# A change to a kernel

A Trainium2 kernel in raw Bass for eight cores. Each change is traced through the code before it is run; then its result is given, and at the end why.

## The inputs

From the reference program:

~~~python
D_MODEL = 1024
BATCH = 8
SEQ = 2048
DEPTH = 1
N_MEM = 256
CONV_DIM = 512
CONV_WIDTH = 31
N_HEADS = 8
N_KV_HEADS = 2
HEAD_DIM = 64
WINDOW = 128
BLOCK = 128
N_MEM_HEADS = 4
MEM_HEAD_DIM = 128
N_BUCKETS = 32
MAX_DISTANCE = 128
N_BRANCHES = 3
D_FF = int(math.ceil(8 * D_MODEL / 3 / 256)) * 256
DEEPNORM_ALPHA = (2 * DEPTH) ** 0.25
DEEPNORM_BETA = (8 * DEPTH) ** -0.25
LN_EPS = 1e-5
NEG_INF = -1e30
ATTN_Q_DIM = N_HEADS * HEAD_DIM
KV_DIM = N_KV_HEADS * HEAD_DIM
MEM_DIM = N_MEM_HEADS * MEM_HEAD_DIM
IN_WIDTHS = (2 * CONV_DIM, ATTN_Q_DIM, KV_DIM, KV_DIM, MEM_DIM, N_BRANCHES * D_MODEL)
IN_DIM = sum(IN_WIDTHS)
kernel_name = "hybrid_conv_window_gqa_memory_encoder"
def setup_inputs(seed: int = 0) -> dict:
    key = jax.random.key(seed)
    ks = jax.random.split(key, 24)
    f32 = jnp.float32
    L = DEPTH
    def nrm(k, shape, scale):
        return jax.random.normal(k, shape, f32) * scale
    beta = DEEPNORM_BETA
    return {
        "x": nrm(ks[0], (BATCH, SEQ, D_MODEL), 1.0),
        "mem": nrm(ks[1], (BATCH, N_MEM, D_MODEL), 1.0),
        "rel_bias": nrm(ks[2], (N_BUCKETS, N_HEADS), 0.5),
        "w_in": nrm(ks[3], (L, D_MODEL, IN_DIM), D_MODEL ** -0.5),
        "b_gate": nrm(ks[4], (L, N_BRANCHES * D_MODEL), 0.1),
        "conv_dw_w": nrm(ks[5], (L, CONV_WIDTH, CONV_DIM), CONV_WIDTH ** -0.5),
        "conv_dw_b": nrm(ks[6], (L, CONV_DIM), 0.02),
        "conv_ln_g": 1.0 + nrm(ks[7], (L, CONV_DIM), 0.02),
        "conv_ln_b": nrm(ks[8], (L, CONV_DIM), 0.02),
        "w_conv_out": nrm(ks[9], (L, CONV_DIM, D_MODEL), beta * CONV_DIM ** -0.5),
        "attn_sink": nrm(ks[10], (L, N_HEADS), 0.5),
        "w_attn_out": nrm(ks[11], (L, ATTN_Q_DIM, D_MODEL), beta * ATTN_Q_DIM ** -0.5),
        "w_mem_kv": nrm(ks[12], (L, D_MODEL, 2 * MEM_DIM), D_MODEL ** -0.5),
        "w_mem_out": nrm(ks[13], (L, MEM_DIM, D_MODEL), beta * MEM_DIM ** -0.5),
        "w_o": nrm(ks[14], (L, D_MODEL, D_MODEL), beta * D_MODEL ** -0.5),
        "ln1_g": 1.0 + nrm(ks[15], (L, D_MODEL), 0.02),
        "ln1_b": nrm(ks[16], (L, D_MODEL), 0.02),
        "w_ffn_in": nrm(ks[17], (L, D_MODEL, 2 * D_FF), D_MODEL ** -0.5),
        "w_ffn_out": nrm(ks[18], (L, D_FF, D_MODEL), beta * D_FF ** -0.5),
        "ln2_g": 1.0 + nrm(ks[19], (L, D_MODEL), 0.02),
        "ln2_b": nrm(ks[20], (L, D_MODEL), 0.02),
    }
~~~

## The kernel

This version passes the check below. Parts that the changes do not touch are left out, as marked.

~~~python
import math
import numpy as np
import concourse.bass as bass
import concourse.mybir as mybir
from concourse.bass_utils import run_bass_kernel_spmd
F32 = mybir.dt.float32
BF16 = mybir.dt.bfloat16
ALU = mybir.AluOpType
AF = mybir.ActivationFunctionType
D = 1024
T = 2048
NMEM = 256
# ... lines 13 to 29 left out
class Eng:
    def __init__(self, nc, eng, name, plan):
        self.nc, self.eng, self.name = nc, eng, name
# ... lines 33 to 39 left out
    def wait(self, deps):
        for tok in _flat(deps):
            if tok[0] == "E":
                _, src, v = tok
# ... lines 44 to 48 left out
                if self.plan is not None:
                    self.eng.wait_ge(src.sem, src.vmap[v])
            else:
# ... lines 52 to 55 left out
                self.eng.wait_ge(sem, val)
                self.seen[k] = val
    def run(self, fn, deps=(), inc=True):
        self.wait(deps)
        ins = fn()
        if inc:
            self.v += 1
            if self.plan is None or self.v in self.plan[self.name]:
                ins.then_inc(self.sem, 1)
                self.real += 1
                self.vmap[self.v] = self.real
            return ("E", self, self.v)
        return None
# ... lines 69 to 85 left out
def _build(plan):
    nc = bass.Bass("TRN2", target_bir_lowering=False)
    def din(name, shape):
        return nc.dram_tensor(name, list(shape), F32, kind="ExternalInput").ap()
    x_d = din("x", [T, D])
# ... lines 91 to 105 left out
    w_out_d = din("w_out", [128, 4, 3, 4, 256])
    w_o_d = din("w_o", [128, 8, D])
    w_f1_d = din("w_f1", [22, 128, 4, 4, 128])
    w_f2_d = din("w_f2", [128, 22, D])
    ln1_d = din("ln1", [2, D])
    ln2_d = din("ln2", [2, D])
    out_d = nc.dram_tensor("out", [T, D], F32, kind="ExternalOutput").ap()
# ... lines 113 to 119 stand in the diff
    dve = Eng(nc, nc.vector, "dve", plan)
    pool = Eng(nc, nc.gpsimd, "pool", plan)
    sp = Eng(nc, nc.sync, "sp", plan)
    engines = [pe, act, dve, pool, sp]
    _slot_n = [0]
    def new_slot(name="s"):
        _slot_n[0] += 1
        return Slot(nc, f"{name}{_slot_n[0]}")
    def dma(e, out, in_, slot, deps=()):
        e.wait(deps)
        e.eng.dma_start(out=out, in_=in_).then_inc(slot.sem, 16)
        slot.count += 16
        return slot.tok()
    ARENA = nc.alloc_sbuf_tensor("arena", [128, int(203.75 * KB) // 2], BF16)
    def V(kb, shape, dt=BF16, p0=0):
        esz = 2 if dt == BF16 else 4
        n = 1
        for s in shape[1:]:
            n *= s
        off = int(round(kb * KB))
        a = ARENA[p0:p0 + shape[0], off // 2: off // 2 + (n * esz) // 2]
        if dt != BF16:
            a = a.bitcast(dt)
        if len(shape) >= 3:
            names = "abcdefg"[:len(shape) - 1]
            pat = "p (" + " ".join(names) + ") -> p " + " ".join(names)
            a = a.rearrange(pat, **{nm: shape[i + 1] for i, nm in enumerate(names[:-1])})
        return a
# ... lines 148 to 156 left out
    stt = nc.alloc_sbuf_tensor("stt", [128, 4, 4], F32)
    mvt = nc.alloc_sbuf_tensor("mvt", [128, 4, 4], F32)
    hsum = nc.alloc_sbuf_tensor("hsum", [128, 2, 16], F32)
# ... lines 160 to 164 left out
    ps = nc.alloc_psum_tensor("ps", [128, 8, 512], F32)
    psb = ps[:].bitcast(BF16)
    class Banks:
# ... lines 168 to 182 left out
        def alloc(self, n=1):
            if self.split:
                return self._take((self.pairs if n == 2 else self.singles).pop(0), n)
            if n == 2 and self.ptr % 2:
                self.ptr = (self.ptr + 1) % 8
            b = self.ptr
            self.ptr = (self.ptr + n) % 8
            return self._take(b, n)
        def release(self, b, tok, n=1):
            for i in range(n):
                self.free[b + i].append(tok)
                self.busy[b + i] = False
            if self.split:
                (self.pairs if n == 2 else self.singles).append(b)
# ... lines 197 to 199 left out
    banks = Banks()
    def bank2(b):
        return ps[:, b:b + 2, :].rearrange("p a b -> p (a b)")
    def mm(out, lhsT, rhs, start, stop, deps=(), inc=False, onto=False):
        return pe.run(lambda: nc.tensor.matmul(out, lhsT, rhs, start=start, stop=stop, skip_group_check=onto), deps, inc)
# ... lines 205 to 209 left out
    UW = T + 48
# ... lines 211 to 248 left out
    def load(out, in_, deps=(), e=None, name="ld"):
        return dma(e or pool, out, in_, new_slot(name), deps)
    t_glu, t_xt = {}, [[None] * 2 for _ in range(4)]
    def load_glu(c, half=None):
# ... lines 253 to 265 left out
    t_identf = pool.run(lambda: nc.gpsimd.affine_select(
        out=ident_f[:], in_=ident_f[:], pattern=[[-1, 128]], compare_op=ALU.not_equal,
        fill=1.0, base=0, channel_multiplier=1), [t_idz])
# ... lines 269 to 310 left out
    def group8(lhs, rhs, k, deps, out=None):
        b, dd = banks.alloc(1)
        for kc in range(8):
# ... lines 314 to 321 left out
        b, tk = group8(lambda kc: wglu[:, c, 1, kc, :], lambda kc: xT[:, k, kc, :], k, [t_glu[c, 1]])
# ... lines 323 to 330 left out
        b, tk = group8(lambda kc: wglu[:, c, 0, kc, :], lambda kc: xT[:, k, kc, :], k, [t_glu[c, 0]])
# ... lines 332 to 340 left out
        b, tk = group8(lambda kc: wq[:, kc, h * 128:(h + 1) * 128], lambda kc: xT[:, k, kc, :], k, [t_wq])
# ... lines 342 to 344 left out
        b, tk = group8(lambda kc: wkv[:, kc, 0:128], lambda kc: xT[:, k, kc, :], k, [t_wkv])
        t_k[k] = evac(kT[:, k * 512:(k + 1) * 512], ps[:, b, :], [tk])
        banks.release(b, t_k[k])
    def p_v(k):
        b, dd = banks.alloc(1)
# ... lines 350 to 357 left out
        b, tk = group8(lambda kc: wqm[:, kc, h * 128:(h + 1) * 128], lambda kc: xT[:, k, kc, :], k, [t_wqm])
# ... lines 359 to 362 left out
    def p_mk(h):
        b, dd = banks.alloc(1)
        for kc in range(8):
# ... lines 366 to 369 left out
    def p_mv(mc):
        b, dd = banks.alloc(1)
        for kc in range(8):
# ... lines 373 to 383 left out
        for _ in range(3):
# ... lines 385 to 390 left out
    def setup_bias():
        b, dd = banks.alloc(1)
# ... lines 393 to 404 left out
    def setup_rev():
        for kb in range(3):
            src = bass.AP(Brev.tensor, Brev[:, 0, kb * 128 + 127:kb * 128 + 128].offset,
# ... lines 408 to 430 left out
    def uq_issue(i):
        k, c = cunits[i]
        r3 = i % 3
        deps = [uq_free[r3], btab["st"], btab["cw"]] + [ud_tok[kk, c] for kk in range(max(k - 1, 0), min(k + 2, 4))]
        for r in range(4):
            lo = 32 + 512 * k - 15 + r
            src = bass.AP(u_d, c * UW + lo, [[4 * UW, 32], [32 * 4 * UW, 4], [1, 540]])
# ... lines 438 to 440 left out
    def conv_steps(k):
        steps = []
        S = {}
        def conv_c(c):
            i = 4 * k + c
            assert len(t_mv) == 2
            b, dd = banks.alloc(1)
            for jg in range(8):
                for j in range(4):
                    tk = mm(ps[32 * j:32 * j + 32, b, :], cw[:, c, j * 8 + jg, :], UQr[i % 3][:, j, 4 * jg:4 * jg + 512],
                            jg == 0, jg == 7, [dd, btab["cw"], uq_tok[i]] if jg == 0 and j == 0 else (),
                            inc=(jg == 7 and j == 3))
# ... lines 453 to 462 left out
        def stats():
            b, dd = banks.alloc(1)
# ... lines 465 to 475 left out
            t1 = dve.run(lambda: nc.vector.tensor_scalar(
                out=mv[:, 0:4], in0=ps[:, b, 0:4], scalar1=1.0 / 512, scalar2=None, op0=ALU.mult), [t_b, cst["sp"]])
            t2 = dve.run(lambda: nc.vector.tensor_scalar(
                out=ex, in0=ps[:, b, 4:8], scalar1=1.0 / 512, scalar2=LN_EPS, op0=ALU.mult, op1=ALU.add), [t_b])
            banks.release(b, t2)
            t3 = dve.run(lambda: nc.vector.tensor_tensor(out=tmp, in0=mv[:, 0:4], in1=mv[:, 0:4], op=ALU.mult), [t1])
            S["v"] = dve.run(lambda: nc.vector.tensor_tensor(out=ex, in0=ex, in1=tmp, op=ALU.subtract), [t2, t3])
        def split():
# ... lines 484 to 487 left out
            for i in range(3):
                o = sp3[:].rearrange("p b (s i) -> p i s b", s=2)[:, i]
                src = v if i == 0 else r
# ... lines 491 to 495 left out
        def tr():
            b, dd = banks.alloc(1)
# ... lines 498 to 503 left out
        def bcast():
            b, dd = banks.alloc(2)
# ... lines 506 to 551 left out
    def w_S(n, kb):
# ... lines 553 to 555 left out
        b, dd = banks.alloc(2)
# ... lines 557 to 566 left out
        def mult():
# ... lines 568 to 571 left out
    def w_V(n):
        res = wst["S", n]
        assert otm_free[n % 2] is not None
        b, dd = banks.alloc(2)
        for g in range(2):
            for h in range(4):
                for i, (kblk, rp, t_b) in enumerate(res):
                    tk = mm(ps[:, b + g, h * 128: h * 128 + 65], PTw[rp][:, g, h * 128:(h + 1) * 128],
                            vaug[:, kblk, g, :], i == 0, i == len(res) - 1,
                            [t_b, dd, t_v[kblk // 4], t_vones] if g + h == 0 else (),
                            inc=(g == 1 and h == 3 and i == len(res) - 1))
# ... lines 583 to 599 left out
    def w_T(n):
        b, dd = banks.alloc(1)
        r = n % 2
        t_o = wst.pop(("V", n))
        of = otm[r].rearrange("p a b c -> p (a b c)")
# ... lines 605 to 609 left out
        src = psb[:, b, 0:512].rearrange("p (a b) -> p a b", a=4)
        t_oT[n] = dve.run(lambda: nc.vector.tensor_copy(qT[:, :, n * 128:(n + 1) * 128], src), [t_tr])
        banks.release(b, t_oT[n])
    def w_steps(n):
        def s0():
            w_S(n, 0)
        def s1():
# ... lines 617 to 631 left out
    def m_S(u):
        tt, h = munits[u]
        r = u % 2
        b, dd = banks.alloc(2)
# ... lines 636 to 641 left out
    def m_V(u):
        tt, h = munits[u]
        r = u % 2
        t_e = mst.pop(("S", u))
        assert om_free[r] is not None
        b, dd = banks.alloc(2)
        for tbl in range(4):
            for mc in range(2):
                tk = mm(ps[:, b + tbl // 2, (tbl % 2) * 256:(tbl % 2) * 256 + 129],
                        PTm[r][:, mc, tbl * 128:(tbl + 1) * 128], vm129[:, mc, h, :], mc == 0, mc == 1,
                        [t_e, dd, t_mv[0], t_mv[1], t_vm1] if (tbl == 0 and mc == 0) else (), inc=(tbl == 3 and mc == 1))
        PTm_free[r] = [tk]
        dn = mdn[:, r, :]
        base = ps[:, b, 0:1].offset
        pstr = ps[:].ap[0][0]
        pst = ps[:, b:b + 2, :].tensor
        den = bass.AP(pst, base + 128, [[pstr, 128], [512, 2], [256, 2]])
        num = bass.AP(pst, base, [[pstr, 128], [512, 2], [256, 2], [1, 128]])
        t_rc = dve.run(lambda: nc.vector.reciprocal(dn[:, 0:4].rearrange("p (a b) -> p a b", a=2), den), [tk])
        rd_b = bass.AP(mdn, dn[:, 0:1].offset, [[mdn[:].ap[0][0], 128], [2, 2], [1, 2], [0, 128]])
        t_o = dve.run(lambda: nc.vector.tensor_tensor(
            out=omtm[r].rearrange("p (a b) c -> p a b c", a=2), in0=num, in1=rd_b, op=ALU.mult), [t_rc, om_free[r]])
        banks.release(b, t_o, 2)
        mst["V", u] = t_o
        om_free[r] = None
    def m_T(u):
        tt, h = munits[u]
        r = u % 2
        t_o = mst.pop(("V", u))
        b, dd = banks.alloc(1)
        for tbl in range(4):
            t_tr = pe.run(lambda: nc.tensor.transpose(
                psb[:, b, tbl * 128:(tbl + 1) * 128], omtm[r][:, tbl, :], ident_bf[:]),
                [t_o, dd, t_ident] if tbl == 0 else (), inc=(tbl == 3))
        om_free[r] = [t_tr]
        t_omT[u] = evac(qmT[:, h, tt * 512:(tt + 1) * 512], psb[:, b, 0:512], [t_tr])
        banks.release(b, t_omT[u])
# ... lines 679 to 686 left out
        return ([(1.0, s)] if u < 16 else []) + ([(1.0, v)] if u else [])
    merged = [V(54, [128, 2, T]), V(116.5, [128, 2, T]), V(124.5, [128, 2, T]), V(132.5, [128, 2, T])]
    wgs = [V(32, [128, 3, 8, 256]), V(175.75, [128, 3, 8, 256])]
    wos = [V(48, [128, 3, 4, 256]), V(187.75, [128, 3, 4, 256])]
    gb = [V(44 + 2 * i, [128, 512], F32) for i in range(2)] + [V(62 + 2 * i, [128, 512], F32) for i in range(3)]
    gb_free = [[] for _ in range(5)]
# ... lines 693 to 700 stand in the diff
        for b in range(3):
            t_wg[dp, b] = load(wgs[r][:, b], w_g_d[:, dp, b], deps)
    def load_wos(dp, deps):
        t_wo_[dp] = load(wos[dp % 2], w_out_d[:, dp], deps)
    def cache_w1(n):
        j0 = w1c["j"]
        w1c["j"] = min(22, j0 + n)
# ... lines 708 to 738 stand in the diff
        bk, tk = group8(lambda kc: wg[:, b, kc, dci * 128:(dci + 1) * 128], lambda kc: xT[:, tt, kc, :], tt, [t_wg[dp, b]])
        r = c_state["i"] % 5
        c_state["i"] += 1
        t = act.run(lambda: nc.scalar.activation(
            gb[r], ps[:, bk, :], AF.Tanh, bias=bgate[:, b * 8 + dc:b * 8 + dc + 1], scale=0.5), [tk, gb_free[r], t_bg])
        banks.release(bk, t)
        c_state[b] = (r, t)
    def c_out(dp, tt, dci, b):
        wo = wos[dp % 2]
        if b == 0:
            src = lambda kc: U0[:, kc, 512 * tt:512 * tt + 512]
            dep = [t_sT[tt, c] for c in range(4)]
        elif b == 1:
            src = lambda kc: qT[:, kc, 512 * tt:512 * tt + 512]
            dep = [t_oT[n] for n in range(4 * tt, 4 * tt + 4)]
        else:
            src = lambda kc: qmT[:, kc, 512 * tt:512 * tt + 512]
            dep = [t_omT[u] for u in range(4 * tt, 4 * tt + 4)]
        bk, dd = banks.alloc(1)
        for kc in range(4):
            tk = mm(ps[:, bk, :], wo[:, b, kc, dci * 128:(dci + 1) * 128], src(kc), kc == 0, kc == 3,
                    [dd, t_wo_[dp], dep] if kc == 0 else (), inc=(kc == 3))
        r, t = c_state[b]
        t_y = dve.run(lambda: nc.vector.scalar_tensor_tensor(
            out=gb[r], in0=gb[r], scalar=1.0, in1=ps[:, bk, :], op0=ALU.add, op1=ALU.mult), [tk, t])
        banks.release(bk, t_y)
        c_state["y", b] = t_y
        c_state["last"] = tk
        if b == 1:
            r0 = c_state[0][0]
            c_state["s"] = pool.run(lambda: nc.gpsimd.tensor_tensor(out=gb[r0], in0=gb[r0], in1=gb[r], op=ALU.add),
                                    [c_state["y", 0], t_y])
            gb_free[r] = [c_state["s"]]
        elif b == 2:
            r0 = c_state[0][0]
            t_mg[dp, tt, dci] = pool.run(lambda: nc.gpsimd.tensor_tensor(
                out=merged[dp][:, dci, tt * 512:(tt + 1) * 512], in0=gb[r0], in1=gb[r], op=ALU.add), [c_state["s"], t_y])
            gb_free[r0] = [t_mg[dp, tt, dci]]
            gb_free[r] = [t_mg[dp, tt, dci]]
    def c_main(dp, tt):
        out = []
        for dci in range(2):
            for b in range(3):
                out.append((1.7, lambda dci=dci, b=b: c_gate(dp, tt, dci, b)))
                out.append((0.85, lambda dci=dci, b=b: c_out(dp, tt, dci, b)))
        return out
    def in_order(order, **queues):
        queues = {k: [it for it in q if it[1] is not None] for k, q in queues.items()}
        at = dict.fromkeys(queues, 0)
        for ch in order:
            queues[ch][at[ch]][1]()
# ... lines 790 to 801 stand in the diff
        return [(1.7, lambda h=h: p_q(k, h)) for h in range(4)]
    def kv_list(k):
        return [(1.7, lambda: p_k(k)), (1.7, lambda: p_v(k))]
    def qm_list(k):
        return [(1.7, lambda h=h: p_qm(k, h)) for h in range(4)]
    def run(fn):
        return (0.0, fn)
    def cat(ls):
        return [x for l in ls for x in l]
    W = [w_steps(n) for n in range(17)]
    M = [m_steps(u) for u in range(17)]
    CV = [conv_steps(k) for k in range(4)]
    straight(g_list(0, [0]))
    setup_bias()
    t_wq = load(wq, w_q_d)
    t_wkv = load(wkv, w_kv_d)
    t_wqm = load(wqm, w_qm_d)
    t_memt = load(memT, memt_d)
    t_wmk = [load(wmk[:, i], w_mkv_d[:, i]) for i in range(2)]
    load_xt(2)
    load_xt(3)
    straight(g_list(0, [1]) + [run(setup_cw)] + g_list(1, [0, 1]) +
# ... lines 824 to 826 left out
    straight(q_list(0) + [run(setup_rev)] + kv_list(0) + q_list(1) + kv_list(1))
    mkv = [(0.9, lambda h=h: p_mk(h)) for h in range(4)] + [(1.7, lambda mc=mc: p_mv(mc)) for mc in range(2)]
    wg_slot = [new_slot("wga") for _ in range(3)]
    wos_slot = new_slot("wosa")
    def wg_drip(b, i):
        def go():
            assert (3, 3) in t_u
            t_wg[0, b] = dma(pool, wgs[0][:, b, 2 * i:2 * i + 2], w_g_d[:, 0, b, 2 * i:2 * i + 2], wg_slot[b], [pe.tok()])
        return (1.0, go, lambda: (3, 3) in t_u)
    def wos_drip(b):
        def go():
            assert (3, 3) in t_q
            t_wo_[0] = dma(pool, wos[0][:, b], w_out_d[:, 0, b], wos_slot, [pe.tok()])
        return (2.0, go, lambda: (3, 3) in t_q)
# ... lines 841 to 847 stand in the diff
             u=[(0.3, lambda u=u: m_T(u)) for u in range(16)], c=cat(CV), g=[wg_drip(b, i) for b in range(3) for i in range(4)],
             o=[wos_drip(b) for b in range(3)], b=[(1.0, load_b)], k=[(1.0, lambda: cache_w1(1))] * 8)
    while due:
        tick()
    banks.merge()
# ... lines 853 to 880 stand in the diff
    e_state = {}
# ... lines 882 to 913 stand in the diff
        return act.run(lambda: nc.scalar.activation(junk, buf, AF.Square, accum_out=st[:, 1:2]), deps)
    def ln_tiny(t_st, k, sum_ap, ei):
        st = stt[:, k % 4, :]
        mv = mvt[:, k % 4, :]
        t1 = dve.run(lambda: nc.vector.tensor_scalar(
            out=mv[:, 0:1], in0=sum_ap, scalar1=1.0 / D, scalar2=None, op0=ALU.mult), [t_st])
        t2 = dve.run(lambda: nc.vector.scalar_tensor_tensor(
            out=mv[:, 1:2], in0=mv[:, 0:1], scalar=mv[:, 0:1], in1=eps_t[:, ei:ei + 1],
            op0=ALU.mult, op1=ALU.subtract), [t1, t_eps])
        return dve.run(lambda: nc.vector.scalar_tensor_tensor(
            out=mv[:, 1:2], in0=st[:, 1:2], scalar=1.0 / D, in1=mv[:, 1:2], op0=ALU.mult, op1=ALU.subtract), [t2])
    def ln_rstd(t3, k, out):
        return pool.run(lambda: nc.gpsimd.tensor_tensor(
            out=out, in0=mvt[:, k % 4, 1:2], in1=eps_t[:, 2:3], op=ALU.pow), [t3, t_eps])
    def ln_center(buf, tab, k, deps):
        return dve.run(lambda: nc.vector.scalar_tensor_tensor(
            out=buf, in0=buf, scalar=mvt[:, k % 4, 0:1], in1=tab, op0=ALU.subtract, op1=ALU.mult), deps)
    def ln_scale(buf, dst, rs, tab, deps):
        return dve.run(lambda: nc.vector.scalar_tensor_tensor(
            out=dst, in0=buf, scalar=rs, in1=tab, op0=ALU.mult, op1=ALU.add), deps)
    def ln_scale_ap(buf, mid, dst, rs, tab, deps):
        t = act.run(lambda: nc.scalar.activation(mid, buf, AF.Identity, scale=rs), deps)
        return pool.run(lambda: nc.gpsimd.tensor_tensor(out=dst, in0=mid, in1=tab, op=ALU.add), [t])
    d_state = {}
    t_x1T = [None] * 16
    def d_mm(tb):
        bO, dO = banks.alloc(2)
        for half in range(2):
            for kc in range(8):
                tk = mm(ps[:, bO + half, :], merged[kc // 2][:, kc % 2, tb * 128:(tb + 1) * 128],
                        w_o_sb[:, kc, half * 512:(half + 1) * 512], kc == 0, kc == 7,
                        [dO, t_wo] + [t_mg[dp, tb // 4, i] for dp in range(4) for i in range(2)]
                        if (half == 0 and kc == 0) else (), inc=(half == 1 and kc == 7))
# ... lines 947 to 972 stand in the diff
        if on_dve:
            t_ln = ln_scale(xb, x1b[r], rs, b1, deps)
        else:
            t_ln = ln_scale_ap(xb, Z[tb % 2], x1b[r], rs, b1, deps)
            z_free[tb % 2] = t_ln
# ... lines 978 to 985 stand in the diff
        bT, dT = banks.alloc(1)
        for kc in range(8):
            t_tr = pe.run(lambda: nc.tensor.transpose(
                psb[:, bT, kc * 128:(kc + 1) * 128], x1b[r][:, kc * 128:(kc + 1) * 128], ident_bf[:]),
                [t_cb, dT] if kc == 0 else (), inc=(kc == 7))
        x1b_free[r] = [t_tr]
        d_state["tr", tb] = (bT, t_tr)
    def d_Tev(tb):
        bT, t_tr = d_state.pop(("tr", tb))
        t_x1T[tb] = act.run(lambda: nc.scalar.copy(
            x1T[:, tb // 8, (tb // 4) % 2, :, (tb % 4) * 128:(tb % 4 + 1) * 128], psb[:, bT, :].rearrange("p (a b) -> p a b", a=8)), [t_tr])
        banks.release(bT, t_x1T[tb])
    s_out = [new_slot("out") for _ in range(3)]
    hb_slot = [new_slot("hb") for _ in range(3)]
    hb_free = [[], [], []]
    hb_tok = {}
    def e_start():
        e_state["dep"] = pe.tok()
# ... lines 1004 to 1123 stand in the diff
            accum_out=hsum[:, 1, tb:tb + 1]), [tk, hb_x[tb]])
        banks.release(bO, t_h, 2)
        t_st2 = ln_stats(xb, [t_h], tb)
        t3 = ln_tiny(t_st2, tb, hsum[:, 1, tb:tb + 1], 0)
        t_rs2 = ln_rstd(t3, tb, rs16[:, 16 + tb:17 + tb])
        t_y = ln_center(xb, ln2t[0], tb, [t3, e_state["ln2"]])
        t_ln = ln_scale(xb, xb, rs16[:, 16 + tb:17 + tb], ln2t[1], [t_rs2, t_y])
        hb_free[r] = [dma(sp, out_d[tb * 128:(tb + 1) * 128, :], xb, s_out[r], [t_ln])]
        load_hb(tb + 3)
    hb_x = {}
    def hb_prep(tb):
        if tb < 16:
            hb_x[tb] = ln_scale_ap(HB[tb % 3], HB[tb % 3], HB[tb % 3], rs16[:, tb:tb + 1], ln1t[:, 1, :], [hb_tok[tb], d_state["rs", tb]])
    chain = {"k": -2}
    def d_chain(last):
        k = chain["k"]
        chain["k"] += 1
        if 0 <= k - 2 < 16:
            d_Tpe(k - 2)
        if k + 2 < 16:
            d_S(k + 2)
# ... lines 1145 to 1156 stand in the diff
            e_start()
            e_sums(0, [c_done])
# ... lines 1159 to 1182 stand in the diff
                load_hb(tb)
            hb_prep(0)
        for tb in range(8 * P, 8 * P + 8):
            if tb % 8 < 7:
                hb_prep(tb + 1)
            f2_block(tb)
# ... lines 1189 to 1195 stand in the diff
    half, max_exact = 16, 8
    base = np.where(rel > 0, half, 0)
    n = np.abs(rel)
    nf = np.maximum(n, 1).astype(np.float32)
    large = max_exact + (np.log(nf / np.float32(max_exact)) / np.float32(math.log(128 / max_exact))
                         * np.float32(half - max_exact)).astype(np.int32)
    large = np.minimum(large, half - 1)
    return base + np.where(n < max_exact, n, large)
def _consts():
    j = np.arange(512)
    rel = j - 255
    valid = (np.abs(rel) <= 128) & (j < 511)
    bucket = _t5_bucket_np(rel.astype(np.int32))
    onehot = np.zeros((32, 512), np.float32)
    onehot[bucket[valid], j[valid]] = 1.0
    relvalid = valid.astype(np.float32)[None, :]
    return onehot, relvalid
def prepare_inputs(inputs):
    f = lambda a: np.ascontiguousarray(np.asarray(a, dtype=np.float32))
    onehot, relvalid = _consts()
    w_in = np.asarray(inputs["w_in"][0], np.float32)
    w_glu = w_in[:, :1024].reshape(8, 128, 2, 4, 128).transpose(1, 3, 2, 0, 4)
    w_q = w_in[:, 1024:1536].reshape(8, 128, 2, 4, 64).transpose(1, 0, 3, 2, 4).reshape(128, 8, 512)
    w_kv = w_in[:, 1536:1792].reshape(8, 128, 256).transpose(1, 0, 2)
    w_qm = w_in[:, 1792:2304].reshape(8, 128, 512).transpose(1, 0, 2)
    w_g = w_in[:, 2304:].reshape(8, 128, 3, 4, 256).transpose(1, 3, 2, 0, 4)
    outs = np.stack([np.asarray(inputs[k][0], np.float32) for k in ("w_conv_out", "w_attn_out", "w_mem_out")], 0)
    w_out = outs.reshape(3, 4, 128, 4, 256).transpose(2, 3, 0, 1, 4)
# ... lines 1224 to 1230 stand in the diff
    dwp = np.concatenate([dww, np.zeros((1, 512), np.float32)], 0)
    dwsc = dwp.reshape(8, 4, 4, 4, 32).transpose(1, 4, 2, 3, 0).reshape(128, 128)
    cv = np.stack([np.asarray(inputs[k][0], np.float32).reshape(4, 128).T
                   for k in ("conv_dw_b", "conv_ln_g", "conv_ln_b")], 1).reshape(128, 12)
    shared = {
        "rbp": f(inputs["rel_bias"]),
        "sinkp": f(np.asarray(inputs["attn_sink"][0])[None, :]),
        "onehot": onehot, "relvalid": relvalid,
        "bgate": f(np.asarray(inputs["b_gate"][0]).reshape(24, 128).T),
        "dwsc": f(dwsc), "cvec": f(cv),
        "w_glu": f(w_glu), "w_q": f(w_q), "w_kv": f(w_kv), "w_qm": f(w_qm), "w_mkv": f(w_mkv),
        "w_g": f(w_g), "w_out": f(w_out), "w_o": f(w_o), "w_f1": f(w_f1), "w_f2": f(w_f2),
        "ln1": f(np.stack([np.asarray(inputs["ln1_g"][0]), np.asarray(inputs["ln1_b"][0])], 0)),
        "ln2": f(np.stack([np.asarray(inputs["ln2_g"][0]), np.asarray(inputs["ln2_b"][0])], 0)),
    }
    x = np.asarray(inputs["x"], np.float32)
    mem = np.asarray(inputs["mem"], np.float32)
    xt = x.reshape(8, 4, 512, 8, 128).transpose(0, 4, 1, 3, 2)
    memt = mem.reshape(8, NMEM, 8, 128).transpose(0, 3, 2, 1)
    return [dict(shared, x=np.ascontiguousarray(x[b]), xt=f(xt[b]), memt=f(memt[b])) for b in range(8)]
def kernel(**inputs):
    in_maps = prepare_inputs(inputs)
    nc = build_nc()
    res = run_bass_kernel_spmd(nc, in_maps, core_ids=list(range(8)))
    return np.stack([np.asarray(r["out"], np.float32) for r in res.results], 0)
~~~

## The check

Each version is built for the chip and then run in the instruction-level simulator with its race detector on. The run must end, and the outputs must be finite and agree with the reference within bounds. A version can fail by a data race, a semaphore race, a deadlock, NaN or inf, wrong values, a read of memory that it has not written, or a refusal by the build. The simulator fills memory that was never written with NaN and refuses most reads of bytes that still belong to an earlier tile. The race detector takes semaphore waits and drains, with what follows from them, as order. Queue order serves between TensorE's matmuls and transposes, except in the row-tile case below; on another engine it does not order a compute instruction's write after an earlier compute instruction's read, whatever the distance. It also counts as data races, when nothing orders them, two engines on one PSUM bank and 32-partition quadrant, reads included; two matmuls from different row tiles of one tiling mode into one bank and quadrant; and two Pool instructions in which different Q7 cores both read or both write the same 16 partitions, the cores being counted from each operand's start partition. A wait on an engine's compute instruction covers its earlier compute instructions. Most reads of SBUF or PSUM bytes last written under another tensor's name are refused, padding included.

## Change 1, to the kernel above

~~~diff
--- before.py
+++ after.py
@@ -113,7 +113,6 @@
     gexp_d = nc.dram_tensor("gexp_scratch", [8, 512], BF16, kind="Internal")
     u_d = nc.dram_tensor("u_scratch", [128, 4, T + 48], BF16, kind="Internal")
     w1b_d = nc.dram_tensor("w1_bf16_cache", [22, 128, 4, 4, 128], BF16, kind="Internal").ap()
-    w1f_d = nc.dram_tensor("w1_forms", [12, 128, 7, 4, 128], BF16, kind="Internal").ap()
     y_d = nc.dram_tensor("y_scratch", [T, D], F32, kind="Internal").ap()
     pe = Eng(nc, nc.tensor, "pe", plan)
     act = Eng(nc, nc.scalar, "act", plan)
@@ -693,8 +692,7 @@
     t_wg, t_wo_ = {}, {}
     c_state = {"i": 0}
     t_mg = {}
-    NFOLD = 12
-    w1c = {"j": NFOLD}
+    w1c = {"j": 0}
     w1_raw = {}
     def load_wg(dp, deps):
         r = dp % 2
@@ -708,31 +706,11 @@
         t = load(w1b_d[j0:w1c["j"]], w_f1_d[j0:w1c["j"]], [pe.tok()])
         for j in range(j0, w1c["j"]):
             w1_raw[j] = t
-    FG = [V(156.5 + 7 * i, [128, 7, 4, 128]) for i in range(2)]
-    fg_slot = [new_slot("fg") for _ in range(2)]
-    fs_slot = [new_slot("fs") for _ in range(2)]
-    fold_ld, fold_st = {}, {}
     def fold(buf, dep):
         G = buf.rearrange("p s k c -> p s (k c)")
-        def twice(sl):
-            return bass.AP(G.tensor, G[:, sl, 0:1].offset, [[G.ap[0][0], 128], [0, 2], [1, 512]])
-        t1 = dve.run(lambda: nc.vector.tensor_tensor(out=G[:, 4:6, :], in0=G[:, 2:4, :], in1=twice(0), op=ALU.add), [dep])
-        dve.run(lambda: nc.vector.tensor_tensor(out=G[:, 6, :], in0=G[:, 1, :], in1=G[:, 0, :], op=ALU.subtract))
-        return dve.run(lambda: nc.vector.tensor_tensor(out=G[:, 2:4, :], in0=G[:, 2:4, :], in1=twice(1), op=ALU.add), [t1])
-    def fold_load(v):
-        if v < NFOLD:
-            fold_ld[v] = dma(pool, FG[v % 2][:, 0:4], w_f1_d[v], fg_slot[v % 2], [fold_st.get(v - 2), a_done])
-    def fold_sum(v):
-        t = fold(FG[v % 2], fold_ld[v])
-        fold_st[v] = dma(sp, w1f_d[v], FG[v % 2], fs_slot[v % 2], [t])
-    fold_n = {"i": 0}
-    def fold_step():
-        i = fold_n["i"]
-        fold_n["i"] += 1
-        if i % 12 == 5 and i >= 12:
-            fold_load(i // 12 + 1)
-        if i % 12 == 11:
-            fold_sum(i // 12)
+        t1 = dve.run(lambda: nc.vector.tensor_tensor(out=G[:, 4:6, :], in0=G[:, 1:3, :], in1=G[:, 0:2, :], op=ALU.subtract), [dep])
+        t2 = dve.run(lambda: nc.vector.tensor_tensor(out=G[:, 6, :], in0=G[:, 2, :], in1=G[:, 4, :], op=ALU.subtract), [t1])
+        return dve.run(lambda: nc.vector.tensor_tensor(out=G[:, 1, :], in0=G[:, 3, :], in1=G[:, 6, :], op=ALU.subtract), [t2])
     def c_gate(dp, tt, dci, b):
         dc = 2 * dp + dci
         wg = wgs[dp % 2]
@@ -790,12 +768,10 @@
             at[ch] += 1
             tick()
         assert all(at[k] == len(queues[k]) for k in queues)
-    def straight(items, folds=False):
+    def straight(items):
         for _, f in items:
             f()
             tick()
-            if folds:
-                fold_step()
     def g_list(k, cs=range(4)):
         return [it for c in cs for it in ((1.7, lambda c=c: g_gate(k, c)), (1.7, lambda c=c: g_a(k, c)))]
     def q_list(k):
@@ -841,7 +817,7 @@
     def load_b():
         load_wg(1, [[t_sT[3, c] for c in range(4)]])
         load_wos(1, [])
-        cache_w1(2)
+        cache_w1(3)
     mains = (qm_list(0) + qm_list(1) + mkv + q_list(2) + kv_list(2) + g_list(2) + g_list(3) + q_list(3) + kv_list(3) +
              qm_list(2) + qm_list(3) + c_main(0, 0) + c_main(0, 1) + c_main(0, 2) + c_main(0, 3))
     in_order(ORDER, a=mains, w=cat(W), m=cat(M), t=[(0.3, lambda n=n: w_T(n)) for n in range(16)],
@@ -853,28 +829,31 @@
     w_o_sb = V(140.5, [128, 8, D])
     ln1t = V(193.75, [128, 2, D], F32)
     ln2t = [V(0, [128, D], F32), V(12, [128, D], F32)]
-    X1 = [V(68 + 4 * i, [128, D], F32) for i in range(12)]
+    X1 = [V(156.5 + 4 * i, [128, D], F32) for i in range(4)] + [V(68 + 4 * i, [128, D], F32) for i in range(12)]
     HB = [V(o, [128, D], F32) for o in (112, 58, 62)]
     x1T = V(0, [128, 2, 2, 8, 512])
-    SA = V(156.5, [128, 5, 4, 512])
+    SA = V(156.5, [128, 3, 4, 512])
     x1b = [V(62 + 2 * i, [128, D]) for i in range(3)]
     w2 = [V(68 + 2 * j, [128, D]) for j in range(22)]
     actT = [V(116.5 + 2 * j, [128, 1024]) for j in range(20)] + [V(54, [128, 1024]), V(56, [128, 1024])]
-    w1s = [V(32 + 7 * i, [128, 7, 4, 128]) for i in range(3)]
-    TG = [[V(176.5 + 8 * n + 2 * i, [128, 512], F32) for i in range(4)] for n in range(2)]
-    TU = [V(4 + 2 * i, [128, 512], F32) for i in range(3)]
+    w1s = [V(o, [128, 7, 4, 128]) for o in (32, 39, 46, 186.5)]
+    TU = [V(168.5 + 2 * i, [128, 512], F32) for i in range(3)]
+    TG = [V(174.5 + 2 * i, [128, 512], F32) for i in range(6)]
     junk = V(201.75, [128, D])
     a_done = pe.tok()
-    fold_load(0)
+    gb[0] = V(172.5, [128, 512], F32)
+    gb_free[0] = [gb_free[0], a_done]
+    cache_w1(4)
     t_ln1 = load(ln1t, bass.AP(ln1_d.tensor, 0, [[0, 128], [D, 2], [1, D]]), [a_done, t_sT[3, 3]], sp)
     load_wg(2, [pe.tok()])
     load_wos(2, [])
-    fold_load(1)
-    straight(cat([c_main(1, tt) for tt in range(4)]), True)
+    cache_w1(4)
+    straight(cat([c_main(1, tt) for tt in range(4)]))
     load_wg(3, [pe.tok()])
     load_wos(3, [])
     t_wo = load(w_o_sb, w_o_d, [a_done])
-    straight(cat([c_main(2, tt) for tt in range(4)]), True)
+    cache_w1(3)
+    straight(cat([c_main(2, tt) for tt in range(4)]))
     dp2_done = pe.tok()
     w1_tok = {}
     s_w2 = new_slot("w2")
@@ -882,32 +861,34 @@
     a_tok = {}
     w2_tok = {}
     def load_w2(j):
-        w2_tok[j] = load(w2[j], w_f2_d[:, j, :], x1_free[j // 2 + (12 if j < 8 else 0)])
-    w1_free = [[dp2_done], [], []]
-    w1_slot = [new_slot("w1") for _ in range(3)]
+        w2_tok[j] = load(w2[j], w_f2_d[:, j, :], x1_free[4 + j // 2])
+    w1_free = [[dp2_done], [dp2_done, gb_free[0]], [], []]
+    w1_slot = [new_slot("w1") for _ in range(4)]
     def load_w1(u):
         if u < 44:
-            r, v = u % 3, u % 22
-            if v < NFOLD:
-                w1_tok[u] = dma(sp, w1s[r], w1f_d[v], w1_slot[r], [w1_free[r], fold_st[v]])
-            else:
-                w1_tok[u] = dma(sp, w1s[r][:, 0:4], w1b_d[v], w1_slot[r], [w1_free[r], w1_raw[v]])
+            w1_tok[u] = dma(sp, w1s[u % 4][:, 0:4], w1b_d[u % 22], w1_slot[u % 4], [w1_free[u % 4], w1_raw[u % 22]])
     def fold_w1(u):
-        if u < 44 and u % 22 >= NFOLD:
-            w1_tok[u] = fold(w1s[u % 3], w1_tok[u])
-    straight(cat([c_main(3, tt) for tt in range(4)]), True)
+        if u < 44:
+            w1_tok[u] = fold(w1s[u % 4], w1_tok[u])
+    t_x, x1_st, x1_free = {}, {}, {}
+    x_slot = [new_slot("x") for _ in range(16)]
+    st_slot = [new_slot("st") for _ in range(16)]
+    def load_x(tb, deps):
+        t_x[tb] = dma(sp, X1[tb], x_d[tb * 128:(tb + 1) * 128, :], x_slot[tb], deps)
+    load_w1(0)
+    load_w1(1)
+    for tb in range(4):
+        load_x(tb, [dp2_done])
+    straight(cat([c_main(3, tt) for tt in range(2)]))
+    fold_w1(0)
+    straight(c_main(3, 2))
+    fold_w1(1)
+    straight(c_main(3, 3))
     c_done = pe.tok()
     g_done = t_mg[3, 3, 1]
-    w1_free[1] = w1_free[2] = [c_done, g_done]
-    t_x, x1_st, x1_free = {}, {}, {}
-    x_slot = [new_slot("x") for _ in range(12)]
-    st_slot = [new_slot("st") for _ in range(12)]
-    def load_x(tb):
-        t_x[tb] = dma(sp, X1[tb % 12], x_d[tb * 128:(tb + 1) * 128, :], x_slot[tb % 12], x1_free.get(tb - 12, [c_done]))
-    for tb in range(12):
-        load_x(tb)
-        if tb in (7, 9):
-            load_w1((tb - 7) // 2)
+    w1_free[2] = w1_free[3] = [c_done, g_done]
+    for tb in range(4, 16):
+        load_x(tb, [c_done])
     x1b_free = [[g_done], [g_done], [g_done]]
     def ln_stats(buf, deps, k):
         st = stt[:, k % 4, :]
@@ -947,26 +928,26 @@
         d_state["mm", tb] = (bO, tk)
     def d_H(tb):
         bO, tk = d_state.pop(("mm", tb))
-        xb = X1[tb % 12]
+        xb = X1[tb]
         t_h = dve.run(lambda: nc.vector.scalar_tensor_tensor(
             out=xb, in0=xb, scalar=2.0 * ALPHA, in1=bank2(bO), op0=ALU.mult, op1=ALU.add,
             accum_out=hsum[:, 0, tb:tb + 1]), [tk, t_x[tb]])
         banks.release(bO, t_h, 2)
         d_state["h", tb] = t_h
     def d_S(tb):
-        d_state["st", tb] = ln_stats(X1[tb % 12], [d_state.pop(("h", tb)), c_done, d_state.get(("st", tb - 1))], tb)
+        d_state["st", tb] = ln_stats(X1[tb], [d_state.pop(("h", tb)), c_done, d_state.get(("st", tb - 1))], tb)
     def d_tiny(tb):
         d_state["t3", tb] = ln_tiny(d_state["st", tb], tb, hsum[:, 0, tb:tb + 1], 1)
-    Z = [V(184.5 + 4 * i, [128, D], F32) for i in range(2)]
+    Z = [V(176.5 + 4 * i, [128, D], F32) for i in range(2)]
     z_free = [None, None]
     def d_Y(tb):
-        xb = X1[tb % 12]
+        xb = X1[tb]
         d_state["y", tb] = ln_center(xb, ln1t[:, 0, :], tb, [d_state["t3", tb], t_ln1])
-        x1_st[tb] = dma(sp, y_d[tb * 128:(tb + 1) * 128, :], xb, st_slot[tb % 12], [d_state["y", tb]])
+        x1_st[tb] = dma(sp, y_d[tb * 128:(tb + 1) * 128, :], xb, st_slot[tb], [d_state["y", tb]])
     def d_rstd(tb):
         d_state["rs", tb] = ln_rstd(d_state.pop(("t3", tb)), tb, rs16[:, tb:tb + 1])
     def d_C(tb, on_dve):
-        xb = X1[tb % 12]
+        xb = X1[tb]
         r = tb % 3
         deps = [d_state["rs", tb], d_state.pop(("y", tb)), x1b_free[r], z_free[tb % 2]]
         rs, b1 = rs16[:, tb:tb + 1], ln1t[:, 1, :]
@@ -978,8 +959,6 @@
         d_state["cb", tb] = t_ln
         d_state["ln"] = t_ln
         x1_free[tb] = [x1_st[tb], t_ln]
-        if tb + 12 < 16:
-            load_x(tb + 12)
     def d_Tpe(tb):
         r = tb % 3
         t_cb = d_state.pop(("cb", tb))
@@ -1004,120 +983,133 @@
         hb_free[1] = [e_state["dep"]]
     sa_tok = {}
     def e_sums(P, deps):
-        q = x1T[:, P].rearrange("p h k t -> p (h k t)")
-        def quarter(i, n=1):
-            return q[:, 2048 * i:2048 * (i + n)].rearrange("p (a b) -> p a b", a=n)
-        def twice(i):
-            return bass.AP(q.tensor, q[:, 2048 * i:2048 * i + 1].offset, [[q.ap[0][0], 128], [0, 2], [1, 2048]])
-        S = SA.rearrange("p s k t -> p s (k t)")
-        t = [t_x1T[8 * P:8 * P + 8], fold_st[NFOLD - 2], fold_st[NFOLD - 1], deps]
-        sa_tok[P, 4] = dve.run(lambda: nc.vector.tensor_tensor(
-            out=S[:, 4:5, :], in0=quarter(3), in1=quarter(0), op=ALU.subtract), t)
-        sa_tok[P, 2] = dve.run(lambda: nc.vector.tensor_tensor(
-            out=S[:, 2:4, :], in0=quarter(1, 2), in1=twice(0), op=ALU.subtract))
-        sa_tok[P, 0] = dve.run(lambda: nc.vector.tensor_tensor(
-            out=S[:, 0:2, :], in0=quarter(1, 2), in1=twice(3), op=ALU.subtract))
-    tg_free = [[c_done], z_free]
-    tu_free = [[]]
-    late = {"act": [], "pool": []}
-    def run_late(kind, n=1):
-        for _ in range(n):
-            if late[kind]:
-                late[kind].pop(0)()
-    def f1_unit(u):
+        A11, A12 = x1T[:, P, 0, 0:4, :], x1T[:, P, 0, 4:8, :]
+        A21, A22 = x1T[:, P, 1, 0:4, :], x1T[:, P, 1, 4:8, :]
+        def sub(out, a, b, d=(), op=ALU.subtract):
+            f = "p k t -> p (k t)"
+            return dve.run(lambda: nc.vector.tensor_tensor(
+                out=out.rearrange(f), in0=a.rearrange(f), in1=b.rearrange(f), op=op), d)
+        t1 = sub(SA[:, 0], A21, A22, [t_x1T[8 * P:8 * P + 8], deps], ALU.add)
+        t2 = sub(SA[:, 1], SA[:, 0], A11, [t1])
+        t3 = sub(A21, A11, A21)
+        t4 = sub(SA[:, 2], A12, SA[:, 1], [t2])
+        sa_tok[P] = [None, t1, t2, t3, t4]
+    t_free = {}
+    unit = {}
+    silu12 = []
+    def f1_operands(u):
         P, v = u // 22, u % 22
-        i, up = v // 2, v % 2
-        n = (v // 2) % 2
-        load_w1(u + 2)
-        W = w1s[u % 3]
-        A11, A22 = x1T[:, P, 0, 0:4, :], x1T[:, P, 1, 4:8, :]
-        T3, T4, T1 = TU if up else TG[n][0:3]
-        t_free = tu_free[0] if up else tg_free[n]
-        (ba, da), (bb, db), (bc, dc), (bd, dd) = [banks.alloc(1) for _ in range(4)]
-        def prod(b, form, rhs, first, deps):
-            for kc in range(4):
-                tk = mm(ps[:, b, :], W[:, form, kc, :], rhs[:, kc, :], first and kc == 0, kc == 3,
-                        deps if kc == 0 else (), inc=(kc == 3), onto=not first)
-            return tk
-        def grab(dst, b, deps):
-            return act.run(lambda: nc.scalar.copy(dst, ps[:, b, :]), deps)
-        tM3 = prod(ba, 2, A11, True, [da, w1_tok[u], t_x1T[8 * P:8 * P + 8]])
-        t3 = grab(T3, ba, [tM3, t_free, sa_tok[P, 0]])
-        run_late("act")
-        tM4 = prod(bb, 5, A22, True, [db])
-        t4 = grab(T4, bb, [tM4])
-        s = pool.run(lambda: nc.gpsimd.tensor_tensor(out=T3, in0=T3, in1=T4, op=ALU.add), [t3, t4])
-        run_late("act")
-        tM1 = prod(bc, 6, SA[:, 4], True, [dc, sa_tok[P, 4]])
-        t1 = grab(T1, bc, [tM1])
-        s1 = pool.run(lambda: nc.gpsimd.tensor_tensor(out=T1, in0=T3, in1=T1, op=ALU.add), [s, t1])
-        run_late("pool", 2)
-        tM6 = prod(bd, 4, SA[:, 3], True, [dd, sa_tok[P, 2]])
-        tM5 = prod(ba, 1, SA[:, 2], False, [t3])
-        tM2 = prod(bb, 0, SA[:, 1], False, [t4, sa_tok[P, 0]])
-        tM7 = prod(bc, 3, SA[:, 0], False, [t1])
-        w1_free[u % 3] = [tM7]
-        e_state["mm"] = tM7
-        def dsub(dst, b, deps, op):
-            return dve.run(lambda: nc.vector.tensor_tensor(out=dst, in0=dst, in1=ps[:, b, :], op=op), deps)
-        g = dsub(T3, ba, [tM5, s1], ALU.subtract)
-        if not up:
-            N = TG[n][3]
-            sg12 = act.run(lambda: nc.scalar.activation(T4, ps[:, ba, :], AF.Silu), [g])
-            banks.release(ba, sg12)
-            h = dsub(T1, bb, [tM2], ALU.subtract)
-            sg21 = act.run(lambda: nc.scalar.activation(N, ps[:, bb, :], AF.Silu), [h])
-            banks.release(bb, sg21)
-        else:
-            sg12, sg21, sg22, sg11 = e_state["sg"]
-            G3, G4, G1, GN = TG[n]
-            j1, j2 = actT[2 * i], actT[2 * i + 1]
-            a_tok[2 * i + 1, 0] = dve.run(lambda: nc.vector.tensor_tensor(
-                out=j2[:, 0:512], in0=ps[:, ba, :], in1=G4, op=ALU.mult), [sg12, g, e_state["dep"]])
-            banks.release(ba, a_tok[2 * i + 1, 0])
-            h = dsub(T1, bb, [tM2], ALU.subtract)
-            a_tok[2 * i, 1] = dve.run(lambda: nc.vector.tensor_tensor(
-                out=j1[:, 512:1024], in0=ps[:, bb, :], in1=GN, op=ALU.mult), [sg21, h])
-            banks.release(bb, a_tok[2 * i, 1])
-        c22 = dsub(T1, bd, [tM6, h], ALU.add)
-        banks.release(bd, c22)
-        c11 = dsub(T3, bc, [tM7, g], ALU.add)
-        banks.release(bc, c11)
-        if not up:
-            e_state["sg"] = [sg12, sg21, None, None]
-            sg = e_state["sg"]
-            def silu22():
-                sg[2] = act.run(lambda: nc.scalar.activation(T1, T1, AF.Silu), [c22])
-            def silu11():
-                sg[3] = act.run(lambda: nc.scalar.activation(T3, T3, AF.Silu), [c11])
-            late["act"] += [silu22, silu11]
-        else:
-            sg = e_state["sg"]
-            def mul22():
-                a_tok[2 * i + 1, 1] = pool.run(lambda: nc.gpsimd.tensor_tensor(
-                    out=j2[:, 512:1024], in0=T1, in1=G1, op=ALU.mult), [c22, sg[2], e_state["dep"]])
-            def mul11():
-                a_tok[2 * i, 0] = pool.run(lambda: nc.gpsimd.tensor_tensor(
-                    out=j1[:, 0:512], in0=T3, in1=G3, op=ALU.mult), [c11, sg[3]])
-                tg_free[n] = [a_tok[2 * i, 0], a_tok[2 * i, 1]]
-                tu_free[0] = [a_tok[2 * i, 0]]
-            late["pool"] += [mul11, mul22] if v == 21 else [mul22, mul11]
-        fold_w1(u + 2)
+        return (P, v // 2, v % 2, w1s[u % 4], x1T[:, P, 0, 0:4, :], x1T[:, P, 0, 4:8, :],
+                x1T[:, P, 1, 0:4, :], x1T[:, P, 1, 4:8, :])
+    def prod(b, W, form, rhs, first, deps):
+        for kc in range(4):
+            tk = mm(ps[:, b, :], W[:, form, kc, :], rhs[:, kc, :], first and kc == 0, kc == 3,
+                    deps if kc == 0 else (), inc=(kc == 3), onto=not first)
+        return tk
+    def grab(buf, b, deps):
+        return act.run(lambda: nc.scalar.copy(buf, ps[:, b, :]), deps)
+    def plus(buf, b, deps):
+        return dve.run(lambda: nc.vector.tensor_tensor(out=buf, in0=buf, in1=ps[:, b, :], op=ALU.add), deps)
+    def silu(buf, src, deps):
+        return act.run(lambda: nc.scalar.activation(buf, src, AF.Silu), deps)
+    def times(dst, up, gate, deps, eng=None):
+        if eng is None:
+            return pool.run(lambda: nc.gpsimd.tensor_tensor(out=dst, in0=up, in1=gate, op=ALU.mult), deps)
+        return dve.run(lambda: nc.vector.tensor_tensor(out=dst, in0=up, in1=gate, op=ALU.mult), deps)
+    def f1_period(cur, prev, fill=lambda: None):
+        if cur is not None:
+            load_w1(cur + 2)
+            P, i, up, W, A11, A12, A21, A22 = f1_operands(cur)
+            n = i % 2
+            s = unit[cur] = {"T": TU if up else [TG[n], TG[2 + n], TG[4], TG[5]], "f": (3, 3, 3) if up else (n, n, 2)}
+            free = t_free.setdefault(("u",) if up else ("g", n), {})
+            s["x"], dx = banks.alloc(1)
+            t = prod(s["x"], W, 0, A11, True, [dx, w1_tok[cur], t_x1T[8 * P:8 * P + 8]])
+            s["t1"] = grab(s["T"][0], s["x"], [t, free.get("11"), tg0])
+        if prev is not None:
+            q = unit[prev]
+            Pq, iq, upq, Wq, A11q, A12q, S3q, A22q = f1_operands(prev)
+            g = unit[prev - 1] if upq else None
+            j1, j2 = actT[2 * iq], actT[2 * iq + 1]
+            sa = sa_tok[Pq]
+            t = prod(q["x"], Wq, 5, S3q, False, [q["tu"], sa[3]])
+            q["t3"] = grab(q["T"][2], q["x"], [t, c_free[upq]])
+        fill()
+        if cur is not None:
+            y, dy = banks.alloc(1)
+            t = prod(y, W, 3, A12, True, [dy])
+            s["c11"] = plus(s["T"][0], y, [t, s["t1"]])
+            banks.release(y, s["c11"])
+            if up:
+                gg = unit[cur - 1]
+                a_tok[2 * i, 0] = times(actT[2 * i][:, 0:512], s["T"][0], gg["T"][0], [s["c11"], gg["g11"], e_state["dep"]])
+                free["11"] = a_tok[2 * i, 0]
+                t_free["g", n]["11"] = a_tok[2 * i, 0]
+        if silu12:
+            silu12.pop()()
+        if prev is not None:
+            z, dz = banks.alloc(1)
+            t = prod(z, Wq, 4, SA[:, 0], True, [dz, sa[1]])
+            q["c22"] = plus(q["T"][2], z, [t, q["t3"]])
+            fill()
+        if cur is not None:
+            t = prod(s["x"], W, 6, SA[:, 1], False, [s["t1"], sa_tok[P][2]])
+            s["tu"] = grab(s["T"][1], s["x"], [t, free.get("12"), tg0])
+            if not up:
+                s["g11"] = silu(s["T"][0], s["T"][0], [s["c11"]])
+        if prev is not None:
+            t = prod(q["x"], Wq, 1, A22q, False, [q["t3"]])
+            if not upq:
+                q["g22"] = silu(q["T"][2], q["T"][2], [q["c22"]])
+                q["g21"] = silu(q["T"][3], ps[:, q["x"], :], [t, d_free[0]])
+                banks.release(q["x"], q["g21"])
+            else:
+                a_tok[2 * iq, 1] = d_free[0] = times(j1[:, 512:1024], ps[:, q["x"], :], g["T"][3], [t, g["g21"], e_state["dep"]], dve)
+                banks.release(q["x"], d_free[0])
+            fill()
+            t = prod(z, Wq, 2, SA[:, 2], False, [q["c22"], sa[4]])
+            w1_free[prev % 4] = [t]
+            e_state["mm"] = t
+            q["c12"] = plus(q["T"][1], z, [t, q["tu"]])
+            banks.release(z, q["c12"])
+            if not upq:
+                def later12():
+                    q["g12"] = silu(q["T"][1], q["T"][1], [q["c12"]])
+                silu12.append(later12)
+            else:
+                a_tok[2 * iq + 1, 1] = times(j2[:, 512:1024], q["T"][2], g["T"][2], [q["c22"], g["g22"], e_state["dep"]])
+                c_free[0] = c_free[1] = a_tok[2 * iq + 1, 1]
+                a_tok[2 * iq + 1, 0] = times(j2[:, 0:512], q["T"][1], g["T"][1], [q["c12"], g["g12"]])
+                t_free["u",]["12"] = t_free["g", iq % 2]["12"] = a_tok[2 * iq + 1, 0]
+        if cur is not None:
+            fold_w1(cur + 2)
+    c_free = [None, None]
+    d_free = [None]
     def load_hb(tb):
         if tb < 16:
             r = tb % 3
             hb_tok[tb] = dma(sp, HB[r], y_d[tb * 128:(tb + 1) * 128, :], hb_slot[r], [x1_st[tb], hb_free[r]])
-    def f2_block(tb):
+    f2_jobs = {}
+    def f2_mms(tb):
         c0 = (tb % 8) * 128
         hh = (tb % 8) // 4
+        bO, dO = banks.alloc(2)
+        if tb % 8:
+            order = [(half, j) for half in range(2) for j in range(22)]
+        else:
+            order = [(half, j) for js in (range(20), range(20, 22)) for half in range(2) for j in js]
+        def job(half, j):
+            return mm(ps[:, bO + half, :], actT[j][:, c0:c0 + 128], w2[j][:, half * 512:(half + 1) * 512], j == 0, j == 21,
+                      [dO if j == 0 else None, w2_tok[j], a_tok[j, hh]], inc=((half, j) == (1, 21)))
+        return bO, [lambda half=half, j=j: job(half, j) for half, j in order]
+    def f2_mm(tb):
+        bO, jobs = f2_jobs.pop(tb, None) or f2_mms(tb)
+        for f in jobs:
+            tk = f()
+        return bO, tk
+    def f2_block(tb):
         r = tb % 3
-        bO, dO = banks.alloc(2)
-        for half in range(2):
-            for j in range(22):
-                tk = mm(ps[:, bO + half, :], actT[j][:, c0:c0 + 128],
-                        w2[j][:, half * 512:(half + 1) * 512], j == 0, j == 21,
-                        [dO if j == 0 else None, w2_tok[j], a_tok[j, hh]] if half == 0 else (),
-                        inc=(half == 1 and j == 21))
+        bO, tk = f2_mm(tb)
         xb = HB[r]
         t_h = dve.run(lambda: nc.vector.scalar_tensor_tensor(
             out=xb, in0=xb, scalar=ALPHA, in1=bank2(bO), op0=ALU.mult, op1=ALU.add,
@@ -1145,12 +1137,11 @@
         if 0 <= k - 2 < 16:
             d_Tev(k - 2)
         if 0 <= k < 16:
-            d_C(k, last or k % 3 == 2)
+            d_C(k, last)
         if 0 <= k + 1 < 16:
+            d_tiny(k + 1)
             d_Y(k + 1)
             d_rstd(k + 1)
-        if k + 2 < 16:
-            d_tiny(k + 2)
     for tb in range(16):
         d_mm(tb)
         if tb == 15:
@@ -1159,24 +1150,30 @@
         d_H(tb)
         if tb >= 1 and tb != 8:
             d_chain(False)
-    w2_order = list(range(8, 22)) + list(range(8))
+    tg0 = [z_free, c_done, g_done]
+    w2_order = list(range(22))
     for u in range(22):
-        f1_unit(u)
-        if u % 3 != 2 and chain["k"] < 18:
+        f1_period(u, u - 1 if u else None)
+        if u % 2 and chain["k"] < 18:
             d_chain(True)
-        if u >= 8:
+        if u >= 11:
             for _ in range(2):
                 if w2_order:
                     load_w2(w2_order.pop(0))
+    def f1_drain(u, tb):
+        f2_jobs[tb] = f2_mms(tb)
+        def fill():
+            for _ in range(5):
+                f2_jobs[tb][1].pop(0)()
+        f1_period(None, u, fill)
+    f1_drain(21, 0)
     assert chain["k"] == 18 and not w2_order
     f1_done = [e_state["mm"]]
     for i in range(2):
         e_state["ln2"] = load(ln2t[i], bass.AP(ln2_d.tensor, D * i, [[0, 128], [1, D]]), f1_done, sp)
-    hb_free[0] = [x1_free[11]]
+    hb_free[0] = [x1_free[15]]
     hb_free[2] = x1b_free
     for P in range(2):
-        run_late("act", 2)
-        run_late("pool", 2)
         if P == 0:
             e_sums(1, [e_state["mm"]])
             for tb in range(3):
@@ -1189,7 +1186,8 @@
         if P == 0:
             hb_prep(8)
             for u in range(22, 44):
-                f1_unit(u)
+                f1_period(u, u - 1 if u > 22 else None)
+            f1_drain(43, 8)
     sp.wait([s.tok() for s in s_out])
     return nc, {e.name: set(e.needed) for e in engines}
 def _t5_bucket_np(rel):
@@ -1224,7 +1222,7 @@
     w_mkv = np.asarray(inputs["w_mem_kv"][0], np.float32).reshape(8, 128, 2, 512).transpose(1, 2, 0, 3)
     w_o = np.asarray(inputs["w_o"][0], np.float32).reshape(8, 128, 1024).transpose(1, 0, 2)
     w1 = np.asarray(inputs["w_ffn_in"][0], np.float32).reshape(2, 4, 128, 2, 11, 2, 128)
-    w_f1 = np.stack([w1[0, :, :, :, :, 0], w1[1, :, :, :, :, 1], w1[0, :, :, :, :, 1], w1[1, :, :, :, :, 0]], 0)
+    w_f1 = np.stack([w1[0, :, :, :, :, 0], w1[0, :, :, :, :, 1], w1[1, :, :, :, :, 1], w1[1, :, :, :, :, 0]], 0)
     w_f1 = w_f1.transpose(4, 3, 2, 0, 1, 5).reshape(22, 128, 4, 4, 128)
     w_f2 = np.asarray(inputs["w_ffn_out"][0], np.float32).reshape(22, 128, 1024).transpose(1, 0, 2)
     dww = np.asarray(inputs["conv_dw_w"][0], np.float32)
~~~

### Trace

1. Inventory, in diff order.
- `w1f_d` is dropped; `w1c` starts at 0.
- FG, the fold slots, `fold_load`, `fold_sum` and `fold_step` go, together with the waits on `fold_st`. `fold` becomes three DVE ops; `straight` loses its `folds` flag.
- `cache_w1` calls become 3, 4, 4 and 3, plus eight of 1.
- X1 becomes 16 buffers, the first four at 156.5. SA shrinks to 3 forms. `w1s` has 4 buffers, TU is at 168.5, TG at 174.5, and `gb[0]` moves to 172.5.
- `load_w1` now reads w1b for every unit; the loads of units 0 and 1 and of X1[0..3] move before dp 3.
- X1 indices lose `% 12`; `load_x(tb + 12)` goes from `d_C`; Z moves to 176.5.
- `e_sums` and the f1 unit are rewritten as a two-stage pipeline; f2 gets prebuilt jobs.
- The chain moves `d_tiny(k + 1)` in front of `d_Y`. `w_f1` is restacked on the host.

2. Is the algebra right? Slots are 0=B11, 1=B12, 2=B22, 3=B21. `G[:, 4:6] = G[:, 1:3] - G[:, 0:2]` gives B12-B11 and B22-B12. Slot 6 is B22-B12+B11, and slot 1 becomes B21 minus slot 6. SA0=A21+A22, SA1=SA0-A11, A21 becomes A11-A21, SA2=A12-SA1. Bank x collects A11·B11, then SA1·slot 6 (grabbed as U2), then S3·slot 5 (grabbed as U3), then A22·slot 1, which gives C21. Bank z holds SA0·slot 4, added to U3 for C22, then SA2·B22, added to U2 for C12. C11 is A11·B11+A12·B21. All four blocks match Winograd's form.

3. Is each w1 row cached before it is read? 8 ones, 3 in `load_b`, then 4, 4 and 3 make 22. `w1_raw[u % 22]` exists for each u and is in the load's deps. The first two loads come after the last `cache_w1(3)`.

4. `fold` order: t2 waits t1 and reads slot 4; the last op waits t2 and writes slot 1, which t1 read. The wait chain covers that.

5. Early reuse at dp 3. `w1s[0]` is 32 to 39, inside `wgs[0]` (32 to 44), whose last reader is dp 2; the load waits `dp2_done`. `w1s[1]` is 39 to 46; bytes 44 to 46 were the old `gb[0]`, and the new `gb_free[0]`, seeded with the old tokens, is waited. `w1s[2]` (46 to 53) and `w1s[3]` (186.5 to 193.5) wait `c_done` and `g_done`. `ln1t` starts at 193.75. X1[0..3] end at 172.5, `gb[0]` is 172.5 to 174.5, and `wgs[1]` begins at 175.75. No live overlap appears. What phase A held at 172.5 is in left-out lines.

6. Bank traffic in `f1_period`. The second product into x waits `s["t1"]`, the third `q["tu"]`, the fourth `q["t3"]`; the second into z waits `q["c22"]`. Each x or z release carries its last reader's token, so PE never meets ACT or DVE on one bank unordered. Only the first product of each bank has `start`, and `onto` covers the others.

7. In-place A21 in `e_sums`: t1 reads A21 on DVE, and t3, with no deps, writes it. Queue order alone would not serve. But t2 stands between them with `[t1]`, so DVE has waited for t1 before t3 is issued. That hazard is closed by t2's wait.

8. Now SA against its new neighbours. SA is `V(156.5, [128, 3, 4, 512])`, 3·4·512·2 = 12 KiB, hence 156.5 to 168.5. X1[0] is 156.5 to 160.5, X1[1] to 164.5, X1[2] to 168.5. So `SA[:, 0]`, 4 KiB, is exactly X1[0]; `SA[:, 1]` is X1[1]; `SA[:, 2]` is X1[2]. Who last touches X1[0]?
- `d_H(0)`, the stats and `ln_center` in `d_Y(0)` write or read it.
- `dma(sp, y_d[...], xb, st_slot[tb], [d_state["y", tb]])` reads it; its token is `x1_st[0]`.
- `d_C(0, False)` reads it on ACT into Z.

9. What does the SA write wait for? `t1 = sub(SA[:, 0], A21, A22, [t_x1T[8 * P:8 * P + 8], deps], ALU.add)` with deps `[c_done]`. `t_x1T[0]` follows the PE transposes, those follow `t_cb`, and that follows the pool add and the ACT read of X1[0]. So the compute readers are ordered. The store is not on this chain: the ACT read and the store both hang from `d_state["y", 0]`, as siblings.

10. Could DVE have learned of `x1_st[0]` otherwise? The places using it are:
- `x1_free[tb] = [x1_st[tb], t_ln]`, read by `load_w2` as `x1_free[4 + j // 2]`, indices 4 to 14, and issued only from u = 11; and `x1_free[15]` for HB.
- `load_hb`, after the first f1 pass.

The removed `load_x(tb + 12)` had waited `x1_free[0..3]` on sp, and `d_H(12)` and later would have waited on those loads. Now loads 0 to 15 are all issued before phase D, with only `[dp2_done]` or `[c_done]`. In the 16-trip loop sp issues nothing but the y stores, each waiting on its DVE centre token. Issue order on sp gives no completion order: the Trainium skill's page "DMA: Bandwidth & Descriptors" names the completion semaphore as the ordering a kernel has.

11. Trips: at tb = 1 the chain runs k = -2, and k = -1 comes at tb = 2 and issues `d_Y(0)` and store 0. At tb = 15, `e_start()` and `e_sums(0, [c_done])` run. `e_start` takes a PE token only. The distance in time is long, so the values are very likely intact, but nothing makes DVE's write of 156.5 to 160.5 wait for `st_slot[0]`. SA1 over X1[1] and SA2 over X1[2] have the same gap against stores 1 and 2.

12. The same gap lies over X1[3], 168.5 to 172.5. TU[0] is 168.5 to 170.5, and ACT's grab at u = 1 waits `[t, free.get("11"), tg0]` with `tg0 = [z_free, c_done, g_done]`; `x1_st[3]` is absent. TG (174.5 to 186.5) covers Z (176.5 to 184.5), and there `z_free` closes the overlap.

13. Remaining places. `ln2t` and the HB loads wait `f1_done`, `x1_free[15]` and `x1b_free`. w2[0] at 68 is X1[4], matched by index 4. In the chain, `d_S(k + 2)` precedes `d_tiny(k + 1)`, whose stats came one call before. No token is used before it is made, so no cycle shows.

14. Weighing. The arithmetic, cache counts and bank handovers hold. The first fault met is the unordered overlap of the y-scratch store's read of X1[0] with DVE's write of SA[:, 0]. It is absent from the wait graph on every schedule, so a detector that goes by waits should report it. The forecast is a data race in SBUF.

Verdict before the run: it fails with a data race (chance of passing: 6 in 100).

### Result

The version failed with a data race.

~~~text
RaceCondition: Single-core race (core 0)
WRITE(arena) without proper synchronization with prior op READ(arena) that updates dq_st97 to 16, but this WRITE only waited on dq_st97 >= 0. The prior op is SDMA packets on HWDGE queue of SP (qSPDynamicHW) engines 0,1,2,3,4,5,6,7,8,9,10,11,12,13,14,15 (#107 on engine 0).
Prior Instruction I-5844 :  SP DMACopy out=[dt.float32@y_scratch_set:[[1024, 128], [1, 1024]]] in=[dt.float32@arena_set+40064:[[52160, 128], [1, 1024]]] queue=qSPDynamicHW mode=Copy oob_is_err=True cce_op=AluOpType.bypass single_packet=False ant_dge_precooked=True  update:S[dq_st97]+=16
Current Instruction I-6432 : DVE TensorTensor out=[dt.bfloat16@arena_set+80128:[[104320, 128], [1, 2048]]] in=[dt.bfloat16@arena_set+4096:[[104320, 128], [1, 2048]], dt.bfloat16@arena_set+6144:[[104320, 128], [1, 2048]]] op=AluOpType.add  update:S[sem_dve]++1
~~~

## Trying a fix

Steps 8 to 11 found it: offsets 40064 (fp32) and 80128 (bf16) both mean byte 160256, 156.5 KB. I-5844 is store 0, I-6432 writes `SA[:, 0]`; `dq_st97` is its unwaited slot. Stores 1 and 2, and step 12's store 3 under TU, need the same waits.

~~~diff
--- before.py
+++ after.py
@@ -1147,9 +1147,9 @@
         if tb == 15:
             e_start()
-            e_sums(0, [c_done])
+            e_sums(0, [c_done, x1_st[0], x1_st[1], x1_st[2]])
         d_H(tb)
         if tb >= 1 and tb != 8:
             d_chain(False)
-    tg0 = [z_free, c_done, g_done]
+    tg0 = [z_free, c_done, g_done, x1_st[3]]
     w2_order = list(range(22))
     for u in range(22):
~~~

DVE waits for stores 0 to 2 before its first SA write, and ACT for store 3 before its first grab, hence before any TU write. Stores up to 11 are issued before `e_sums(0, [c_done])`, so every token exists, and each store depends only on earlier DVE work, so no cycle arises. No buffer moves. The remaining risk is a second fault later in the rewritten f1 pipeline or f2 jobs, which the run has not reached; reading them shows none. Chance of passing: 77 in 100.

The patched version passed the check.

The run confirms that the two hunks together pass the check; the patched version was not run on a chip. The patch cures the fault: each new tenant's first write now waits for the completion of the stores that read the old one. It gives up the overlap of stores 0 to 2 with DVE's first SA write, and of store 3 with ACT's first grab. That grab is unit 0's write of `TG[0]`, so the wait on store 3 comes one unit before the first TU write needs it. The `tg0` hunk was not tested alone, so its need rests on reading the code.

## Why change 1 failed

The rule that decides the case stands on the Trainium skill's page "DMA: Bandwidth & Descriptors" and in the message: a DMA is known to be done when its completion semaphore has its full count, and here neither DVE nor anything that DVE had waited for had waited for that count. Before the change SA lay over FG, whose stores `e_sums` waited for through `fold_st`, and X1 started at 68. On a chip, too, nothing orders the store's read of `X1[0]` before DVE's write, so the store could pick up sums and leave wrong rows in `y_d`; the long gap makes that unlikely.

The trace in hindsight. Steps 8 to 11 decided it: equal bytes for two tenants, then the search for any wait on the store. Step 12 named a second gap, `TU[0]` over `X1[3]`; no message reports it, and the patched version closes it through `tg0`. The gaps for `SA[:, 1]` and `SA[:, 2]` in step 11 are closed by the longer `e_sums` deps. Step 5 left one doubt, about phase A's use of 172.5, on left-out lines; the patched version still has that placement and passes the check.

To carry over. When a change moves buffers onto new neighbours, or drops a wait that also ordered a DMA, list every outstanding DMA that reads or writes the old tenant. Then find what orders its completion before the first write by the new tenant, such as a token in that write's deps, an earlier wait on the same engine, or a token that itself follows from such a wait. A sibling reader's token does not cover the store.
